# A change to a kernel

A Trainium2 kernel in Tile. Each change is traced through the code before it is run; then its result is given, and at the end why.

## The inputs

From the reference program:

~~~python
D_MODEL = 1024
BATCH = 1
SEQ = 512
DEPTH = 2
MEM_TOKENS = 256
N_BRANCH = 4
BRANCH_DIM = 512
CONV_DIM = 512
CONV_WIDTH = 3
DSA_HEADS = 8
DSA_HEAD_DIM = 64
IDX_HEADS = 8
IDX_DIM = 64
TOPK_MAX = 256
Q_BLOCK = 128
HG_HEADS = 4
HG_DK = 128
HG_DV = 128
HG_CHUNK = 64
MEM_HEADS = 4
MEM_HEAD_DIM = 128
ROPE_THETA = 500000.0
ROT_DIM = DSA_HEAD_DIM // 4
FFN_DIM = ((8 * D_MODEL // 3 + 255) // 256) * 256
EPS = 1e-6
SPLIT_SIZES = (CONV_DIM, CONV_DIM, CONV_DIM,
               DSA_HEADS * DSA_HEAD_DIM, DSA_HEAD_DIM, DSA_HEAD_DIM,
               IDX_HEADS * IDX_DIM, IDX_DIM, IDX_HEADS,
               HG_HEADS * HG_DK, HG_HEADS * HG_DK, HG_HEADS * HG_DV, HG_HEADS * HG_DV,
               MEM_HEADS * MEM_HEAD_DIM,
               N_BRANCH * D_MODEL)
IN_COLS = sum(SPLIT_SIZES)
kernel_name = 'hybrid_gated_conv_dsa_hgrn2_mem'
_drawn_inputs = setup_inputs
def setup_inputs(seed: int = 0) -> dict:
    key = jax.random.key(seed)
    ks = jax.random.split(key, 20)
    f32 = jnp.float32
    def nrm(k, shape, scale):
        return jax.random.normal(k, shape, f32) * scale
    def gain(k, shape):
        return 1.0 + 0.02 * jax.random.normal(k, shape, f32)
    return {
        'x': nrm(ks[0], (BATCH, SEQ, D_MODEL), 1.0),
        'mem': nrm(ks[1], (BATCH, MEM_TOKENS, D_MODEL), 1.0),
        'positions': jnp.broadcast_to(jnp.arange(SEQ, dtype=jnp.int32), (BATCH, SEQ)),
        'norm_mix': gain(ks[2], (DEPTH, D_MODEL)),
        'w_in': nrm(ks[3], (DEPTH, D_MODEL, IN_COLS), D_MODEL ** -0.5),
        'conv_w': nrm(ks[4], (DEPTH, CONV_WIDTH, CONV_DIM), CONV_WIDTH ** -0.5),
        'dsa_q_norm': gain(ks[5], (DEPTH, DSA_HEAD_DIM)),
        'dsa_k_norm': gain(ks[6], (DEPTH, DSA_HEAD_DIM)),
        'hgrn_lower_bounds': nrm(ks[7], (DEPTH, HG_HEADS * HG_DK), 0.5),
        'hgrn_out_norm': gain(ks[8], (DEPTH, HG_DV)),
        'mem_norm': gain(ks[9], (D_MODEL,)),
        'mem_w_kv': nrm(ks[10], (DEPTH, D_MODEL, 2 * MEM_HEADS * MEM_HEAD_DIM), D_MODEL ** -0.5),
        'mem_q_norm': gain(ks[11], (DEPTH, MEM_HEAD_DIM)),
        'mem_k_norm': gain(ks[12], (DEPTH, MEM_HEAD_DIM)),
        'w_lift': nrm(ks[13], (DEPTH, N_BRANCH, BRANCH_DIM, D_MODEL), BRANCH_DIM ** -0.5),
        'w_out': nrm(ks[14], (DEPTH, D_MODEL, D_MODEL), D_MODEL ** -0.5),
        'norm_ffn': gain(ks[15], (DEPTH, D_MODEL)),
        'ffn_w_up': nrm(ks[16], (DEPTH, D_MODEL, 2 * FFN_DIM), D_MODEL ** -0.5),
        'ffn_w_down': nrm(ks[17], (DEPTH, FFN_DIM, D_MODEL), FFN_DIM ** -0.5),
    }
def setup_inputs(seed=0):
    import zlib
    import numpy as np
    out = dict(_drawn_inputs(seed))
    spreads = {}
    factors = {'dsa_q_norm': 8.0,
     'dsa_k_norm': 8.0,
     'hgrn_lower_bounds': 4.192,
     'hgrn_out_norm': 5.98,
     'mem_norm': 8.0,
     'mem_q_norm': 8.0,
     'mem_k_norm': 8.0,
     'norm_ffn': 2.704}
    for name, (base, spread) in spreads.items():
        noise = np.random.default_rng([zlib.crc32(name.encode()), seed]).standard_normal(out[name].shape)
        drawn = base * np.exp(spread * noise) if base else spread * noise
        out[name] = __import__('jax').numpy.asarray(drawn.astype(out[name].dtype))
    for name, factor in factors.items():
        out[name] = (out[name] * factor).astype(out[name].dtype)
    return out
~~~

## The kernel

This version passes the check below. Parts that the changes do not touch are left out, as marked.

~~~python
import math
from contextlib import ExitStack
from itertools import chain
import numpy as np
import concourse.bass as bass
import concourse.tile as tile
from concourse import mybir
from concourse.masks import make_identity
from concourse._compat import with_exitstack
F32 = mybir.dt.float32
F32R = mybir.dt.float32r
I32 = mybir.dt.int32
# ... lines 13 to 16 left out
PSUM = bass.MemoryType.PSUM
P = 128
S = 512
NT = S // P
D = 1024
KD = D // P
DEPTH = 2
MEM = 256
HD = 64
ROT = 16
TOPK = 128
CH = 64
NCH = S // CH
FF = 2816
EPS = 1e-6
ROPE_THETA = 500000.0
C_AX, C_AB, C_AC, C_DQ, C_DK, C_IQ, C_IK = 0, 512, 1024, 1536, 2048, 2176, 2688
C_GQ, C_GF, C_GI, C_GG, C_MQ, C_GATE = 2760, 3272, 3784, 4296, 4808, 5320
REPL = -3.0e38
NONC = -2.0e38
OFF = -1.0e30
AHEAD = 3000
EARLY = ["mmbcmmbmmbsccsmmcsssmsccbmb", "mnmbmmbmmcbsccsmmcsssmsccbmb"]
MM_BUFS = 3
TR_BUFS = 3
# ... lines 42 to 48 stand in the diff
MV_BUFS, MP_BUFS = 1, 3
R1, R2 = 6, 3
def pieces(value, bits, count):
    out, rest = [], value
    for _ in range(count):
        e = math.floor(math.log2(rest))
        q = 2.0 ** (e - bits + 1)
        c = math.floor(rest / q) * q
        out.append(c)
        rest -= c
    return out + [float(np.float32(rest))]
@with_exitstack
def hybrid_trunk(ctx: ExitStack, tc: tile.TileContext, x, mem, positions, norm_mix, w_in, conv_w,
                 dsa_q_norm, dsa_k_norm, hgrn_lower_bounds, hgrn_out_norm, mem_norm, mem_w_kv,
                 mem_q_norm, mem_k_norm, w_lift, w_out, norm_ffn, ffn_w_up, ffn_w_down, out):
    nc = tc.nc
    act, dve, pe, pool = nc.scalar, nc.vector, nc.tensor, nc.gpsimd
    consts = ctx.enter_context(tc.tile_pool(name="consts", bufs=1))
    start = ctx.enter_context(ExitStack())
    state = ctx.enter_context(tc.tile_pool(name="state", bufs=1))
    wpool = ctx.enter_context(tc.tile_pool(name="weights", bufs=2))
    pmm = ctx.enter_context(tc.tile_pool(name="pmm", bufs=MM_BUFS, space=PSUM))
    pat = ctx.enter_context(tc.tile_pool(name="pat", bufs=2, space=PSUM))
    sp = start.enter_context(tc.tile_pool(name="start", bufs=1))
    order = mybir.DependencyInfo(mybir.DependencyClass.NoSync, mybir.DependencyReason.DATA)
# ... lines 74 to 77 left out
    def A(dst, src, func, **kw):
        name = tables.get(func)
        if name is not None and name != table["set"]:
            load = act.preload_act_table_set(name)
            for u in table["users"]:
                tc.add_manual_dep(load.ins, u.name, order, reason="table set")
            table.update(set=name, load=load.ins, users=[])
        i = act.activation(dst, src, func, **kw)
        if name is not None:
            tc.add_manual_dep(i.ins, table["load"].name, order, reason="table set")
            table["users"].append(i.ins)
        return i
    def mm_ps():
        return pmm.tile([P, 512], F32, name="mm")
    def at_ps():
        return pat.tile([P, 512], F32, name="at", bufs=AT_BUFS)
    def tr_ps():
        return pat.tile([P, 512], F32, name="tr", bufs=TR_BUFS)
    def f(ap):
        return ap.bitcast(F32)
# ... lines 98 to 124 left out
    ps = tr_ps()
    for _ in range(WARM):
# ... lines 127 to 130 left out
    for lo, src in ((0, norm_mix.rearrange("l (c p) -> (l c) p", p=P)),
                    (16, norm_ffn.rearrange("l (c p) -> (l c) p", p=P))):
        nc.scalar.dma_start(rows[lo:lo + src.shape[0], :], src)
# ... lines 134 to 136 left out
    for hf in range(2):
        c = slice(hf * D // 2, (hf + 1) * D // 2)
        nc.sync.dma_start(mem_in[:, :, c], mem[0][:, c].rearrange("(t p) d -> p t d", p=P))
    prm_m = consts.tile([P, KD], F32, name="prm_m")
    ps = tr_ps()
# ... lines 142 to 145 left out
    def parameters():
        ps = tr_ps()
# ... lines 148 to 159 left out
    for lo, src in ((74, mem_q_norm), (76, mem_k_norm), (40, conv_w.rearrange("l w (c p) -> (l w c) p", p=P)),
                    (64, hgrn_lower_bounds.rearrange("l (c p) -> (l c) p", p=P)), (72, hgrn_out_norm)):
        nc.gpsimd.dma_start(rows[lo - 8:lo - 8 + src.shape[0], :], src)
    gq_raw, gq_b, gk_b = [], [], []
    for l in range(DEPTH):
        a = sp.tile([P, HD], F32, name=f"gq_raw{l}")
        nc.gpsimd.dma_start(a, bass.AP(tensor=dsa_q_norm.tensor, offset=dsa_q_norm.offset + l * HD,
                                       ap=[[0, P], [1, HD]]))
        gq_raw.append(a)
        b = consts.tile([P, HD], F32, name=f"gk{l}")
        nc.gpsimd.dma_start(b, bass.AP(tensor=dsa_k_norm.tensor, offset=dsa_k_norm.offset + l * HD,
                                       ap=[[0, P], [1, HD]]))
        gk_b.append(b)
    def rstd(dst, ms, y, a):
        i = A(y, ms, AF.Ln, bias=eps[:, 0:1])
        A(y, y, AF.Exp, scale=-0.5, bias=half[:, 0:1])
        A(a, y, AF.Square, scale=2.0)
        dve.scalar_tensor_tensor(a, ms, EPS, a, op0=OP.add, op1=OP.mult)
        dve.scalar_tensor_tensor(dst, a, 3.0, y, op0=OP.subtract, op1=OP.mult, reverse0=True)
        return i
    def rstd_into(dst, ms, scratch, n):
        return rstd(dst, ms, scratch(n), scratch(n))
    def small(n, name="small", bufs=12):
        return consts.tile([P, 8], F32, name=name, bufs=bufs)[:, :n]
    def sigmoid(dst, z, e):
        A(e, z, AF.Abs)
        A(e, e, AF.Exp, scale=-1.0)
# ... lines 187 to 193 stand in the diff
            self.parts = []
            for k in range(0, kt, self.step):
                e = min(kt, k + self.step)
                m = (e - k) * n
# ... lines 198 to 204 stand in the diff
                with tc.high_priority(offset=AHEAD):
                    i = A(hi, raw, AF.Copy)
                    while behind:
                        tc.add_manual_dep(i.ins, behind.pop().ins.name, order, reason="accumulators first")
                    dve.tensor_sub(lo, raw, f(hi))
                    while after_hi:
                        tc.add_manual_dep(after_hi.pop().ins, i.ins.name, order, reason="weights first")
                self.parts.append((range(k, e), hi, lo))
        def at(self, k):
            hi, lo = self.parts[k // self.step][1:]
            return hi[:, k % self.step, :], lo[:, k % self.step, :]
        def tile(self, k, j):
            hi, lo = self.at(k)
            return hi[:, j * P:(j + 1) * P], lo[:, j * P:(j + 1) * P]
    def wchunk(src, kt, n):
        return Chunk(src, kt, n)
    def pair(a, k, s=slice(None)):
        return a[0][:, k, s], a[1][:, k, s]
    def features(w, a, js, k0=0, kt=None, pss=None, made=None, late_lo=False):
        kt = w.kt if kt is None else kt
        pss = [mm_ps() for _ in js] if pss is None else pss
        for ks, _, _ in w.parts:
            for part in range(2) if late_lo and not ks[0] else (None,):
                for j, ps in zip(js, pss):
                    for k in ks:
                        last = mm3(ps, w.tile(k, j), pair(a, k0 + k), k0 + k == 0, k0 + k == kt - 1, part=part)[-1]
# ... lines 231 to 239 stand in the diff
        for w in ws:
            for ks, _, _ in w.parts:
                for t, ps in enumerate(pss):
                    for k in ks:
                        mm3(ps, pair(a, k0 + k, slice(t * P, (t + 1) * P)), w.at(k), k0 + k == 0, k0 + k == kt - 1)
            k0 += w.kt
    def mm3(ps, a, b, first, last, more=False, part=None):
        ah, al = a
        bh, bl = b
        made = []
        if part != 1:
            made += [pe.matmul(ps, ah, bh, start=first, stop=False, skip_group_check=more),
                     pe.matmul(ps, ah, bl, start=False, stop=False, skip_group_check=more)]
        if part != 0:
            made += [pe.matmul(ps, al, bh, start=False, stop=last, skip_group_check=more)]
        return made
    x_dram = nc.dram_tensor("x_spill", [P, KD, S], F32, kind="Internal").ap()
    wu_dram = nc.dram_tensor("up_sums", [DEPTH, FF // 512, 4, P, 4, 512], F32, kind="Internal").ap()
    wt_dram = nc.dram_tensor("w_sums", [DEPTH, P, FF // 256, 4, 512], F32, kind="Internal").ap()
    xt_dram = nc.dram_tensor("x_tokens", [P, NT, D], F32, kind="Internal").ap()
    kv_dram = [nc.dram_tensor(f"kv{l}", [P, 4, 2, 2, MEM], F32, kind="Internal").ap() for l in range(DEPTH)]
    def new_h():
        return (state.tile([P, KD, S], F32R, name="h_hi", bufs=1),
                state.tile([P, KD, S], F32R, name="h_lo", bufs=1))
    def h_chunk(h, ssq, c, gain, xs):
        A(h[0][:, c, :], xs, AF.Copy, scale=gain)
        dve.scalar_tensor_tensor(h[1][:, c, :], xs, gain, f(h[0][:, c, :]), op0=OP.mult, op1=OP.subtract)
        if ssq is None:
# ... lines 268 to 278 left out
    def column_means(ps, ones, sq, hi, lo, scale=1.0):
# ... lines 280 to 283 left out
    def norm_feature(ssq):
        ps = tr_ps()
        norm_mms.extend(column_means(ps, ones_hr, ssq, *(scratch512(S).bitcast(F32R) for _ in range(2)), scale=P / D))
# ... lines 287 to 290 left out
    def norm_token(ssq):
        ps = tr_ps()
# ... lines 293 to 297 left out
    def steps(*gens):
        gens = list(gens)
        while gens:
            for g in list(gens):
                if next(g, gens) is gens:
# ... lines 303 to 307 left out
    def rope_tables():
# ... lines 309 to 311 left out
        ps = tr_ps()
# ... lines 313 to 323 left out
        def nearest(dst, src, scale):
            dve.tensor_scalar(dst, src, scale, None, op0=OP.mult)
# ... lines 326 to 331 left out
                dve.scalar_tensor_tensor(r, n, -c, r, op0=OP.mult, op1=OP.add)
        nearest(q, n, 0.25)
        dve.scalar_tensor_tensor(q, q, -4.0, n, op0=OP.mult, op1=OP.add)
        dve.scalar_tensor_tensor(qa, q, -1.0, q, op0=OP.mult, op1=OP.max)
        dve.tensor_mul(y2, r, r)
        for dst, top in ((sn, 9), (cs, 10)):
            dve.tensor_scalar(dst, y2, -1.0 / (top * (top - 1)), 1.0, op0=OP.mult, op1=OP.add)
            for k in range(top - 2, 1, -2):
                dve.tensor_mul(dst, dst, y2)
                dve.tensor_scalar(dst, dst, -1.0 / (k * (k - 1)), 1.0, op0=OP.mult, op1=OP.add)
        dve.tensor_mul(sn, sn, r)
        dve.tensor_scalar(n, qa, -1.0, 2.0, op0=OP.mult, op1=OP.add)
        dve.tensor_mul(q, q, n)
        dve.tensor_scalar(qa, qa, -1.0, 1.0, op0=OP.mult, op1=OP.add)
        for d, u, v, op in ((sin2, sn, cs, OP.add), (cos2, cs, sn, OP.subtract)):
            dve.tensor_mul(y2, u, qa)
            dve.tensor_mul(t1, v, q)
            dve.tensor_tensor(y2, y2, t1, op=op)
            for hf in range(2):
                dve.tensor_copy(d[:, :, hf * 8:hf * 8 + 8], y2.rearrange("p (a b) -> p a b", b=ROT // 2))
    h = new_h()
    mem_ss = small(2, name="mem_ss", bufs=1)
    mem_r = small(2, name="mem_r", bufs=1)
    mem_sq = sp.tile([P, D], F32, name="mem_sq")
    mt = (sp.tile([P, KD, MEM], F32R, name="mt_hi"), sp.tile([P, KD, MEM], F32R, name="mt_lo"))
# ... lines 357 to 363 stand in the diff
            if c == 2:
                behind.append(i)
            dve.scalar_tensor_tensor(mt[1][:, c, :], ps[:, :MEM], g_mem(c), f(mt[0][:, c, :]),
                                     op0=OP.mult, op1=OP.subtract)
        for t in range(2):
            sq = A(mem_sq, mem_in[:, t, :], AF.Square, scale=D ** -0.5, accum_out=mem_ss[:, t:t + 1])
            tc.add_manual_dep(sq.ins, i.ins.name, order, reason="operands first")
        rstd_into(mem_r, mem_ss, small, 2)
        dve.tensor_copy(mem_r4.rearrange("p (a b) -> p a b", b=2), mem_r[:, :, None].to_broadcast([P, 2, 2]))
        dve.tensor_mul(mem_r2, mem_r4, mem_r4)
    norms = []
    def first_h():
        xin = sp.tile([P, NT, D], F32, name="xin")
        xs = small(NT, "xs", 1)
        x_sq = sp.tile([P, D], F32, name="x_sq")
# ... lines 379 to 386 stand in the diff
            if hf == 0:
                yield
        rstd_into(r_t, xs, small, NT)
        ps = tr_ps()
        for t in range(NT):
            diag = sp.tile([P, P], F32, name="diag", bufs=2)
            dve.tensor_scalar(diag, ident, r_t[:, t:t + 1], float(P), op0=OP.mult, op1=OP.mult)
            pe.matmul(ps[:, t * P:(t + 1) * P], ones_h, diag, start=True, stop=True)
        A(r_b, ps, AF.Copy)
        norms.extend((r_t, r_b))
        xc = sp.tile([P, KD, S], F32, name="xc")
        for c in range(KD):
            ps = tr_ps()
            for t in range(NT):
                pe.transpose(ps[:, t * P:(t + 1) * P], xin[:, t, c * P:(c + 1) * P], ident)
            A(xc[:, c, :], ps, AF.Copy)
            h_chunk(h, None, c, g_mix(0, c), xc[:, c, :])
            if c % 2:
                yield
        nc.scalar.dma_start(x_dram, xc)
    def mem_kv(l):
        kv = sp.tile([P, 4, 2, 2, MEM], F32R, name="kv", bufs=1)
        for q in range(2):
# ... lines 410 to 418 stand in the diff
                for j in range(2):
                    sq = sp.tile([P, P], F32, name="mk_sq", bufs=2)
                    A(sq, ku[:, j, :], AF.Square, scale=P ** -0.5, accum_out=ms[:, 2 * t + j:2 * t + j + 1])
                kus.append(ku)
            dve.tensor_mul(ms, ms, mem_r2)
            rstd_into(r, ms, small, 4)
            dve.tensor_mul(r, r, mem_r4)
            for t in range(2):
                for j in range(2):
                    dve.tensor_scalar(kus[t][:, j, :], kus[t][:, j, :], r[:, 2 * t + j:2 * t + j + 1], None, op0=OP.mult)
            for j in range(2):
                ps = tr_ps()[:, :MEM]
                for t in range(2):
                    pe.transpose(ps[:, t * P:(t + 1) * P], kus[t][:, j, :], ident)
                hi, lo = kv[:, 2 * q + j, 0, 0, :], kv[:, 2 * q + j, 0, 1, :]
                A(hi, ps, AF.Copy, scale=col(76 + l))
                dve.scalar_tensor_tensor(lo, ps, col(76 + l), f(hi), op0=OP.mult, op1=OP.subtract)
            nc.scalar.dma_start(kv_dram[l][:, 2 * q:2 * q + 2, 0], f(kv[:, 2 * q:2 * q + 2, 0]))
            yield
        for q in range(2):
            w = wchunk(mem_w_kv[l][:, 512 + q * 256:512 + (q + 1) * 256], KD, 256)
            for t in range(2):
                ps = mm_ps()[:, :256]
                tokens(w, mt, t, ps)
# ... lines 443 to 454 left out
    for _ in chain(kv0, h0):
# ... lines 456 to 469 left out
    mx, e0, e1, sm, z0 = (small(H4) for _ in range(5))
# ... lines 471 to 489 left out
    def mixer(l, h, norms, cm):
# ... lines 491 to 504 left out
        def lift(n, y, merged, last=None):
            def gates(m):
                gw = wchunk(w_in[l][:, C_GATE + n * D + m * P:C_GATE + n * D + (m + 2) * P], KD, 256)
                gs = [gate_tile()[:, :S] for _ in range(2)]
                made = first_gates if n == 0 and m == 0 else None
                for g, ps in zip(gs, features(gw, h, (0, 1), made=made, late_lo=made is not None)):
# ... lines 511 to 516 left out
            for m in range(0, KD, 2):
# ... lines 518 to 523 left out
                for i in range(2):
# ... lines 525 to 531 left out
                    if last is not None:
                        last(m + i)
                yield
        def pool_(name, side="right"):
            return tc.tile_pool(name=name, bufs=1, side=side, reuse_waits="tile")
        def run(*gens):
            gens = list(gens)
            while gens:
                for g in list(gens):
                    if next(g, gens) is gens:
                        gens.remove(g)
        def script(steps, gens):
            for c in steps:
                next(gens[c], None)
            for name, g in gens.items():
                if name != "s":
                    for _ in g:
                        pass
        def weave(main, back, ratio):
            for _ in main:
                for _ in range(ratio):
                    next(back, None)
            for _ in back:
                pass
        def conv_branch(y):
            for c2 in range(2):
# ... lines 558 to 567 left out
                for j, ps in enumerate(features(w, h, (0, 1))):
# ... lines 569 to 579 left out
                for j, ps in enumerate(features(w, h, (0, 1))):
# ... lines 581 to 586 left out
        def mem_branch(mp, y_m):
            r2 = small(NT, "r2", 1)
            dve.tensor_mul(r2, r_t, r_t)
            for q in range(2):
# ... lines 591 to 596 left out
                qgs, rss, made = [], [], []
                pqs = features(w, h, (0, 1), made=made)
                while norm_mms:
                    tc.add_manual_dep(norm_mms.pop().ins, made[-1].ins.name, order, reason="products first")
                for j, pq in enumerate(pqs):
# ... lines 602 to 608 left out
                    pm = tr_ps()
# ... lines 610 to 618 left out
                for j in range(2):
# ... lines 620 to 622 left out
                    for hf in range(2):
                        ps = at_ps()
                        for i in range(2):
                            s = slice((2 * hf + i) * P, (2 * hf + i + 1) * P)
# ... lines 627 to 631 left out
                        dve.tensor_mul(mx, mx, rs[:, 2 * hf:2 * hf + 2])
                        prs = []
                        for i in range(2):
                            p = mp.tile([P, MEM], F32, name="mprob", bufs=MP_BUFS)
                            A(p, ps[:, i * MEM:(i + 1) * MEM], AF.Exp, bias=mx[:, i:i + 1],
                              scale=rs[:, 2 * hf + i:2 * hf + i + 1], accum_out=sm[:, i:i + 1])
                            prs.append(p)
                        dve.reciprocal(sm, sm)
                        pp = tr_ps()
                        for i, p in enumerate(prs):
# ... lines 642 to 648 left out
                        py = at_ps()[:, :2 * P]
                        for b in range(2):
                            d = slice(b * P, (b + 1) * P)
                            mm3(py, (v[:, 0, d], v[:, 1, d]), (ph[:, b, :], pl[:, b, :]), b == 0, b == 1)
                        d = slice(hf * 2 * P, (hf + 1) * 2 * P)
# ... lines 654 to 656 left out
        def values(hv):
            ws = [wchunk(w_in[l][k0 * P:(k0 + 4) * P, C_GI:C_GI + 512], 4, 512) for k0 in (0, 4)]
            pss = [mm_ps() for _ in range(MM_BUFS)] + [tr_ps()]
            tokens_wide(ws, h, KD, pss)
            for t, ps in enumerate(pss):
                with tc.high_priority(offset=AHEAD):
                    i = A(hv[:, t, :], ps, AF.Copy, scale=r_t[:, t:t + 1])
                (after_hi if t else behind).append(i)
            yield
        with pool_("dsa") as dp:
# ... lines 667 to 671 left out
            def dots(ps, q, k, hh, t, n):
                s = slice(t * P, (t + 1) * P)
                return [pe.matmul(ps, q[:, hh, s], k[0][:, :n], start=True, stop=False),
                        pe.matmul(ps, q[:, hh, s], k[1][:, :n], start=False, stop=True)]
            def attend(t, dp2, y_b):
                n = (t + 1) * P
                s = slice(t * P, (t + 1) * P)
                pts = []
                for q in range(2):
                    probs = []
                    for i in range(4):
                        ps = at_ps()[:, :n]
# ... lines 684 to 696 left out
                    for b in range(t + 1):
                        pp = tr_ps()
# ... lines 699 to 706 left out
                pv = tr_ps()
                for q, pt in enumerate(pts):
                    c = slice(q * 2 * P, (q + 1) * 2 * P)
                    for b in range(t + 1):
                        for e in range(2):
                            i = pe.matmul(pv[e * HD:(e + 1) * HD, c], vt[:, b, :], pt[:, b, e * 2 * P:(e + 1) * 2 * P],
                                          start=b == 0, stop=b == t)
                            if q == 0 and b == 0:
                                tc.add_manual_dep(i.ins, turn.ins.name, order, reason="turns first")
                                tc.add_manual_dep(i.ins, copied[max(t - 1, 0)].ins.name, sync, reason="values together")
# ... lines 717 to 721 left out
            with pool_("idx") as ip:
# ... lines 723 to 726 left out
                def rope(u, heads, t):
# ... lines 728 to 734 left out
                    hf = ROT // 2
                    dve.tensor_sub(v[:, :, 0:hf], a[:, :, 0:hf], b[:, :, hf:])
                    dve.tensor_add(v[:, :, hf:], a[:, :, hf:], b[:, :, 0:hf])
# ... lines 738 to 746 left out
                def heads_T(dst, h0, u, heads, t):
                    ps = tr_ps()[:, :heads * HD]
# ... lines 749 to 751 left out
                    s = slice(t * P, (t + 1) * P)
                    for e in range(2):
                        d = dst[:, h0 + e:h0 + heads:2, s]
                        src = ps[e * HD:(e + 1) * HD]
                        A(d[0:HD], src, AF.Copy)
                        dve.tensor_sub(d[HD:P], src, f(d[0:HD]))
# ... lines 758 to 762 left out
                def twin(ps, t, c0, norm, dst):
# ... lines 764 to 770 left out
                    ps = tr_ps()[:, :P]
                    pe.transpose(ps, u.rearrange("p a b -> p (a b)"), ident)
                    s = slice(t * P, (t + 1) * P)
# ... lines 774 to 798 left out
                def select(t):
                    n = (t + 1) * P
                    score = ip.tile([P, S], F32, name="score", bufs=1)[:, :n]
                    for hh in range(8):
                        ps = at_ps()[:, :n]
# ... lines 804 to 820 left out
                def projections():
                    for c0, n, handle in ((C_DK, 256, c_kv), (C_DK + 256, 256, c_iq), (C_DK + 512, 200, c_last),
                                          (C_DQ, 256, c_q(0)), (C_DQ + 256, 256, c_q(1))):
                        w = wchunk(w_in[l][:, c0:c0 + n], KD, n)
                        for t in range(NT):
                            ps = mm_ps()[:, :n]
                            tokens(w, h, t, ps)
# ... lines 828 to 839 left out
            with pool_("att", "left") as dp2:
                first_gates, first_dots = [], []
                weave(chain(values(hv), lift(0, y_a, merged)), chain(*(attend(t, dp2, y_b) for t in range(NT))), R2)
                for i in first_dots:
                    tc.add_manual_dep(i.ins, first_gates[0].ins.name, order, reason="gates first")
        with pool_("hgrn") as hp:
# ... lines 846 to 860 left out
            def logits():
                for q in range(2):
                    for nm, base in (("zf", C_GF), ("zq", C_GQ), ("zg", C_GG)):
                        w = wchunk(w_in[l][:, base + q * 256:base + (q + 1) * 256], KD, 256)
                        for j, ps in enumerate(features(w, h, (0, 1))):
# ... lines 866 to 869 left out
            def head(hh):
# ... lines 871 to 874 left out
                c = slice(hh, hh + 1)
# ... lines 876 to 919 left out
                pa = at_ps()
                for t in range(NT):
                    s = slice(t * P, (t + 1) * P)
# ... lines 923 to 928 left out
                pk = tr_ps()
# ... lines 930 to 934 left out
                pu = tr_ps()
# ... lines 936 to 945 left out
                po = at_ps()
                for t in range(NT):
                    s = slice(t * P, (t + 1) * P)
# ... lines 949 to 956 left out
                pm = tr_ps()
# ... lines 958 to 985 left out
    def residual(xT, w2d, a, kt, cols, h2, ssq2, gain, turn=None):
        def turned(m):
            ps = tr_ps()
# ... lines 989 to 992 left out
        for m0 in range(0, KD, cols // P):
            w = wchunk(w2d[:, m0 * P:m0 * P + cols], kt, cols)
            pss = [mm_ps() for _ in range(cols // P)]
            for js in ([range(cols // P)] if m0 + cols // P < KD else [[j] for j in range(cols // P)]):
                features(w, a, js, 0, kt, [pss[j] for j in js])
            for j in range(cols // P):
                m = m0 + j
                dve.tensor_add(xT[:, m, :], xT[:, m, :], pss[j])
                h_chunk(h2, ssq2, m, gain(m), xT[:, m, :])
                if turn is None:
# ... lines 1003 to 1005 left out
    class Pairs:
        def __init__(self, tiles):
            self.tiles = tiles
        def __getitem__(self, at):
            _, k, s = at
            return self.tiles[k // 2][:, k % 2 * 2:k % 2 * 2 + 2, :].rearrange("p a b -> p (a b)")[:, s]
    def add_down(x_chunk, w2d, a, kt, acc, h2, ssq2, gain):
        def turned(m, xc):
            ps = tr_ps()
# ... lines 1015 to 1017 left out
        for m0 in range(0, KD, 2):
            w = wchunk(w2d[:, m0 * P:(m0 + 2) * P], kt, 256)
            xs = [x_chunk(m0 + j) for j in range(2)]
            pss = [mm_ps() for _ in range(2)]
            if m0:
                for j, xc in enumerate(xs):
                    turned(m0 + j, xc)
            for js in ([range(2)] if m0 + 2 < KD else [[0], [1]]):
                features(w, a, js, 0, kt, [pss[j] for j in js])
            if not m0:
                for j, xc in enumerate(xs):
                    turned(m0 + j, xc)
            for j, xc in enumerate(xs):
                m = m0 + j
                i = dve.tensor_add(xc, xc, pss[j])
# ... lines 1033 to 1038 left out
    C1, C2 = slice(512, 1024), slice(0, 512)
    def raw_tile(fp, turn=[0, None]):
        if turn[1] is not fp:
            turn[:] = 0, fp
        turn[0] += 1
        if turn[0] in (5, 6) or turn[0] > 6 and turn[0] % 3 == 0:
            return fp.tile([P, 2, 512], F32, name="w_raw7", bufs=2)
        return wpool.tile([P, 1024], F32, name="w_raw", bufs=RAW_BUFS).rearrange("p (k n) -> p k n", n=512)
    def follow(i, earlier):
        for e in earlier:
            tc.add_manual_dep(i.ins, e.ins.name, order, reason="additions first")
    first_split = []
    def follow_all(later, i):
        for e in later:
            tc.add_manual_dep(e.ins, i.ins.name, order, reason="weights first")
    def split(raw, earlier=()):
        n = raw.shape[1]
        hi, lo = (wpool.tile([P, 2, 512], F32R, name=nm, bufs=W_BUFS)[:, :n, :] for nm in ("w_hi", "w_lo"))
        with tc.high_priority(offset=AHEAD):
            two = A(hi, raw, AF.Copy), dve.tensor_sub(lo, raw, f(hi))
            follow(two[1], earlier)
            if first_split:
                for i, e in zip(first_split.pop(), two):
# ... lines 1062 to 1064 left out
    def weight_sums(l, gate):
        last = [gate]
        def move(dst, src, **kw):
            i = nc.gpsimd.dma_start(dst, src, **kw)
            tc.add_manual_dep(i.ins, last[0].ins.name, sync, reason="one by one")
            last[0] = i
        def four(sums, b11, b21, b12, b22):
            t3, t1, t2, t4 = sums
            for dst, one, two in ((t1, b11, b12), (t2, t1, b22), (t4, t2, b21), (t3, b12, b22)):
                for d, x in zip(dst, one):
                    move(d, x)
                for d, x in zip(dst, two):
                    move(d, x, accum_op=OP.add)
        def up_sums(n):
            def block(e, g):
                c = g * FF + n * 512
                b = ffn_w_up[l][e * 512:(e + 1) * 512, c:c + 512].rearrange("(k p) n -> p k n", p=P)
                return b[:, 0:2, :], b[:, 2:4, :]
            four([(wu_dram[l, n, j][:, 0:2, :], wu_dram[l, n, j][:, 2:4, :]) for j in range(4)], *(block(e, g) for g in range(2) for e in range(2)))
        rows = ffn_w_down[l].rearrange("(i e p) n -> p i e n", e=2, p=P)
        def down_sums(*i):
            i = slice(*i)
            four([(wt_dram[l, :, i, j],) for j in range(4)], *((rows[:, i, e, c],) for c in (C1, C2) for e in range(2)))
        up_sums(0)
        down_sums(0, 2)
        down_sums(10, 11)
        up_sums(1)
        up_sums(2)
        down_sums(2, 4)
        down_sums(4, 6)
        up_sums(3)
        up_sums(4)
# ... lines 1097 to 1109 stand in the diff
            A(h_, src, AF.Copy)
            dve.tensor_sub(l_, src, f(h_))
        put(A11, 1, g0[:, :HALF])
        put(A12, 2, g1)
        s2, s1 = g0[:, :HALF], g0[:, HALF:]
        dve.tensor_sub(s1, g1[:, HALF:], s1)
        dve.scalar_tensor_tensor(s2, s1, -1.0, s2, op0=OP.mult, op1=OP.subtract)
        both = g1.rearrange("p (a b) -> p a b", b=HALF)
        dve.scalar_tensor_tensor(both, both, -1.0, s2[:, None, :].to_broadcast([P, 2, HALF]),
                                 op0=OP.mult, op1=OP.subtract)
        put(S2, 2, g0)
        put(S4, 2, g1)
        return hi, lo
    def down(fp, w2d, sums, idx, ops, evict, final, turns):
        n = len(ops)
        b0 = mm_ps()
        ba, bb, bc = [mm_ps(), mm_ps()], [b0, tr_ps()], [at_ps(), at_ps()]
        def prod(bank, i, o, b, start, stop, more=False, tiles=(0, 1)):
            hi, lo = ops[i]
            made = []
            for t in tiles:
                s = slice(t * P, (t + 1) * P)
                made += mm3(bank[t], (hi[:, o, s], lo[:, o, s]), b, start, stop, more)
            return made
        def load(*srcs):
            raw = raw_tile(fp)[:, :sum(x.shape[1] for x in srcs), :]
            k = 0
            for x in srcs:
                nc.sync.dma_start(raw[:, k:k + x.shape[1], :], x)
                k += x.shape[1]
            return raw
        rows = w2d.rearrange("(i e p) n -> p i e n", e=2, p=P)
        for i in range(n):
# ... lines 1143 to 1152 stand in the diff
            if len(two) == 2 and two[0][0] == two[1][0]:
                srcs = [sums[:, idx[two[0][0]], SUM1 + two[0][1]:SUM1 + two[0][1] + 2]]
            else:
                srcs = [sums[:, idx[i], SUM1 + k:SUM1 + k + 1] for i, k in two]
            done += split(load(*srcs), added if b > 3 else ())
            for j in range(n):
                if b < 3 * j + 3 <= b + 2:
                    q5, q6, q4 = done[3 * j:3 * j + 3]
                    todo = [(bc, S1, q5, j == 0, False), (ba, S2, q6, False, True), (bb, A22, q4, j == 0, False)]
                    for bank, o, p, first, more in ([todo[1], todo[0], todo[2]] if j == n - 1 else todo):
                        prod(bank, j, o, p, first, j == n - 1, more)
        added = evict(ba, 0, C2) + evict(bc, 2, C2)
        if n != 3:
            later = added + evict(bb, 2, C1)
        late = []
        for k in range(n):
            p7, p3 = split(load(sums[:, idx[k], SUM3:SUM3 + 1], rows[:, idx[k], 1:2, C2]),
                           later if n > 3 and k > 1 else added if k else ())
            if n == 3 and k == 2:
                evict(bb, 2, C1)
            main = prod(ba, k, S3, p7, False, k == n - 1, True)
            late.append((bc, k, S4, p3, False, k == n - 1, True))
            if k < n - (3 if final else 2):
                prod(*late.pop(0))
        for q, t in [(q, t) for t in range(2) for q in late] if final else [(q, t) for q in late for t in range(2)]:
            for i in prod(*q, tiles=(t,)):
                follow(i, main[-1:])
        evict(ba, 2, C2, True)
        evict(ba, 2, C1, True)
        evict(bc, 0, C2, True, True)
    def left_sums(fp, h):
        raw = fp.tile([P, NT, D], F32, name="acc").rearrange("p a b -> p (a b)").rearrange("p (k s) -> p k s", s=S)
        adds = [dve.tensor_add(raw[:, k:k + 2, :], f(h[0][:, k:k + 2, :]), f(h[1][:, k:k + 2, :])) for k in range(0, KD, 2)]
        g0, g1 = raw[:, 0:4, :], raw[:, 4:8, :]
# ... lines 1187 to 1189 left out
        hs = [fp.tile([P, 12, HALF], F32R, name=nm) for nm in ("hs_hi", "hs_lo")]
        h1 = [fp.tile([P, 7, HALF], F32R, name=nm, bufs=N_OPS)[:, 0:4, :] for nm in ("a_hi", "a_lo")]
        def put(o, src):
            A(o[0], src, AF.Copy)
            dve.tensor_sub(o[1], src, f(o[0]))
# ... lines 1195 to 1201 left out
    def ffn(l, h, ssq):
# ... lines 1203 to 1208 left out
        with tc.tile_pool(name="ffn", bufs=1, reuse_waits="tile") as fp:
            def x_chunk(m):
                xc = fp.tile([P, S], F32, name="fu", bufs=4)
# ... lines 1212 to 1215 left out
            hs, h1, adds = left_sums(fp, h)
# ... lines 1217 to 1221 left out
            def product(bank, o, src, first):
                for e in range(2):
                    raw = raw_tile(fp)
                    nc.sync.dma_start(raw, src[:, 2 * e:2 * e + 2, :])
                    w = split(raw)
                    for t, ps in enumerate(bank):
                        for j in range(2):
                            k = 2 * e + j
                            a = [where[o](x, k)[:, t * P:(t + 1) * P] for x in lefts]
                            i = mm3(ps, a, w[j], first and k == 0, k == 3, not first)[0]
                            while t and last_turn:
                                tc.add_manual_dep(i.ins, last_turn.pop().ins.name, order, reason="turns first")
            def up_set(n, between=None, later=None):
# ... lines 1235 to 1238 left out
                b0 = mm_ps()
                ba, bb = [mm_ps(), mm_ps()], [b0, tr_ps()]
# ... lines 1241 to 1244 left out
                def copies(bank, name, bufs):
                    ts = [fp.tile([P, 512], F32, name=name, bufs=bufs) for _ in bank]
# ... lines 1247 to 1249 left out
                product(ba, A11, block(0, 0), True)
                g = copies(ba, "fg", 2)
                if n == 0:
                    first_split.extend((((), adds[2:]), (after_split[mark:] + copied, adds[1:2])))
                product(bb, A12, block(1, 0), True)
                with now():
                    for t in range(2):
                        dve.tensor_add(g[t], g[t], bb[t])
                        A(g[t], g[t], AF.Silu, scale=r_t[:, t:t + 1])
                if between is not None:
                    between()
                bc = [at_ps(), at_ps()]
                product(ba, S2, sums[SUM2], False)
                v = copies(ba, "fu", 4)
                product(bc, S1, sums[SUM1], True)
                u = copies(bc, "fu", 4)
                product(ba, S3, sums[SUM3], False)
                with now():
                    for t in range(2):
                        dve.tensor_add(u[t], u[t], ba[t])
                if later is not None:
                    later()
                product(bc, S4, block(1, 1), False)
                with now():
                    for t in range(2):
                        dve.tensor_add(v[t], v[t], bc[t])
                        dve.scalar_tensor_tensor(v[t], v[t], nr_t[:, t:t + 1], g[t], op0=OP.mult, op1=OP.mult)
                product(ba, A22, sums[SUM4], False)
                with now():
                    for t in range(2):
                        z = fp.tile([P, 512], F32, name="fg", bufs=2)
                        A(z, ba[t], AF.Silu, scale=r_t[:, 2 + t:3 + t])
                        dve.scalar_tensor_tensor(u[t], u[t], nr_t[:, 2 + t:3 + t], z, op0=OP.mult, op1=OP.mult)
                return v + u
            def up_wide(bank):
                c = FF // 512 * 512
                w = wchunk(w_up.rearrange("(k p) (g c) -> p k g c", p=P, g=2)[:, :, :, c:c + 2 * P], KD, 512)
                us = [fp.tile([P, NT, P], F32, name="fu", bufs=4) for _ in range(2)]
                tokens_wide([w], h, KD, bank)
                with tc.high_priority(offset=2 * AHEAD):
                    for t, ps in enumerate(bank):
                        for j, u in enumerate(us):
# ... lines 1292 to 1295 left out
            turns = []
            def turned(us, j, name="fx", bufs=2):
                ps = tr_ps()
                turns.extend(pe.transpose(ps[:, t * P:(t + 1) * P], us[t][:, j * P:(j + 1) * P], ident) for t in range(NT))
                g = fp.tile([P, S], F32, name=name, bufs=bufs)
                A(g, ps, AF.Copy)
                return g
            def pairs_of(us, plain, names=("fx", "fx")):
                gs = [[turned(us, 2 * i + j, names[i]) for j in range(2)] for i in range(2)] if names[1] != names[0] else None
                return [operands(fp, *(gs[i] if gs else (turned(us, 2 * i + j) for j in range(2))), plain, N_OPS)
# ... lines 1306 to 1308 left out
            def narrow_block():
                us = up_wide([at_ps(), at_ps(), tr_ps(), tr_ps()])
                narrow.append(operands(fp, turned(us[0], 0, "fy", 1), turned(us[1], 0), False, N_OPS))
            touched = {(t, c.start) for t in (0, 2) for c in (C1, C2)} if last else set()
            def new_acc():
                nonlocal acc
                acc = fp.tile([P, NT, D], F32, name="acc")
                if last:
                    x_in(0)
            for part, idx in enumerate(((10, 0, 1), (2, 3, 4, 5), (6, 7, 8, 9))):
                if part == 0:
# ... lines 1320 to 1322 left out
                    ops = narrow + pairs_of(us, False, ("fx", "fg"))
                else:
                    if part == 1:
                        for e in range(2):
                            A(h[e][:, 0:4, HALF:], f(h1[e]), AF.Copy)
                        where[S1] = lambda x, k: x[0][:, k, HALF:]
                    ops = pairs_of(up_set(2 * part - 1), False)
                    us = up_set(2 * part)
                    turns.clear()
                    ops += pairs_of(us, part == 2 and not last, ("fx", "fg"))
                final = last and part == 2
                def evict(bank, t0, cols, done=False, tail=False):
                    tail = final and tail
                    adds = []
                    with tc.high_priority(offset=2 * AHEAD):
                        if (t0, cols.start) not in touched:
                            touched.add((t0, cols.start))
                            for t, ps in enumerate(bank):
                                A(acc[:, t0 + t, cols], ps, AF.Copy, scale=-1.0 if cols is C2 else 1.0)
                            return adds
                        for t, ps in enumerate(bank):
                            for w in (slice(0, 256), slice(256, 512)) if tail else (slice(0, 512),):
                                c = slice(cols.start + w.start, cols.start + w.stop)
                                d = acc[:, t0 + t, c]
                                adds.append((dve.tensor_sub if cols is C2 else dve.tensor_add)(d, d, ps[:, w]))
                                if final and done:
                                    q = nc.scalar if tail and w.start else nc.sync if t0 or tail else nc.gpsimd
# ... lines 1350 to 1356 stand in the diff
            add_down(x_chunk, ffn_w_down[l][idx[n] * 256:(idx[-1] + 1) * 256, :], [Pairs(t) for t in zip(*ops[n:])],
                     2 * len(ops[n:]), acc, h2, ssq2, lambda c: g_mix(l + 1, c))
            return h2, ssq2
    for l in range(DEPTH):
        with ExitStack() as ctx_mix:
            h, ssq = mixer(l, h, (lambda: (norm_token(ssq), lambda: norm_feature(ssq))) if l else (lambda: norms), ctx_mix)
        h, ssq = ffn(l, h, ssq)
_INS = ['x', 'mem', 'positions', 'norm_mix', 'w_in', 'conv_w', 'dsa_q_norm', 'dsa_k_norm',
        'hgrn_lower_bounds', 'hgrn_out_norm', 'mem_norm', 'mem_w_kv', 'mem_q_norm', 'mem_k_norm',
        'w_lift', 'w_out', 'norm_ffn', 'ffn_w_up', 'ffn_w_down']
_OUTS = [((1, 512, 1024), 'float32')]
def kernel(**inputs):
    import numpy as _np
    import concourse.bacc as _bacc
    import concourse.tile as _tile
    from concourse import mybir as _mybir
    from concourse.bass_utils import run_bass_kernel_spmd as _run
    nc = _bacc.Bacc("TRN2", target_bir_lowering=False, num_devices=1)
    arrays, args = {}, []
    for name in _INS:
        a = _np.ascontiguousarray(inputs[name])
        arrays[f"in_{name}_dram"] = a
        args.append(nc.dram_tensor(f"in_{name}_dram", a.shape, _mybir.dt.from_np(a.dtype), kind="ExternalInput").ap())
    for i, (shape, dtype) in enumerate(_OUTS):
# ... lines 1381 to 1387 left out
~~~

## The check

Each version is built for the chip and then run in the instruction-level simulator with its race detector on. The run must end, and the outputs must be finite and agree with the reference within bounds. A version can fail by a data race, a semaphore race, a deadlock, NaN or inf, wrong values, a read of memory that it has not written, or a refusal by the build. The simulator fills memory that was never written with NaN and refuses most reads of bytes that still belong to an earlier tile. Tile gives a tile its slot at its first write; tiles of one tag take their slots in the order in which the code first writes them, while other ready work may be reordered; a deadlock over slots is found when the kernel is built.

## Change 1, to the kernel above

~~~diff
--- before.py
+++ after.py
@@ -42,7 +42,7 @@
 AT_BUFS = 2
 HB = 2
 HG = ["zzzHHlHHzzzHlHHHll", "zzzHHHHlzzzHHHHlll"]
-WARM = 12
+WARM = 9
 LOOK = ["0010", "0010"]
 N_OPS = 4
 W_BUFS, RAW_BUFS, G_BUFS, PT_BUFS, PR_BUFS = 3, 4, 4, 2, 5
@@ -187,7 +187,7 @@
         A(e, e, AF.Ln, bias=one[:, 0:1])
         dve.scalar_tensor_tensor(e, z, 0.0, e, op0=OP.min, op1=OP.subtract)
         A(dst, e, AF.Exp)
-    behind, after_hi = [], []
+    behind, after_hi, loaded = [], [], [None]
     class Chunk:
         def __init__(self, src, kt, n):
             self.kt, self.step = kt, min(kt, 1024 // n)
@@ -198,7 +198,7 @@
                 raw, hi, lo = (wpool.tile([P, 1024], dt, name=nm, bufs=b)[:, :m].rearrange("p (k n) -> p k n", n=n)
                                for nm, dt, b in (("w_raw", F32, RAW_BUFS), ("w_hi", F32R, W_BUFS), ("w_lo", F32R, W_BUFS)))
                 if len(src.shape) == 2:
-                    nc.sync.dma_start(raw, src[k * P:e * P].rearrange("(k p) n -> p k n", p=P))
+                    loaded[0] = nc.sync.dma_start(raw, src[k * P:e * P].rearrange("(k p) n -> p k n", p=P))
                 else:
                     for g in range(2):
                         nc.sync.dma_start(raw.rearrange("p k (g c) -> p k g c", g=2)[:, :, g, :], src[:, k:e, g, :])
@@ -231,9 +231,9 @@
             if made is not None:
                 made.append(last)
         return pss
-    def tokens(w, a, t, ps, k0=0, kt=None):
+    def tokens(w, a, t, ps, k0=0, kt=None, first=0):
         kt = w.kt if kt is None else kt
-        for k in range(k0, k0 + w.kt):
+        for k in range(k0 + first, k0 + w.kt):
             mm3(ps, pair(a, k, slice(t * P, (t + 1) * P)), w.at(k - k0), k == 0, k == kt - 1)
     def tokens_wide(ws, a, kt, pss):
         k0 = 0
@@ -357,7 +357,7 @@
     mem_r2, mem_r4 = small(4, name="mem_r2", bufs=1), small(4, name="mem_r4", bufs=1)
     def mem_in_T():
         for c in range(KD):
-            ps = tr_ps()
+            ps = at_ps() if c in (2, 4) else tr_ps()
             for t in range(2):
                 pe.transpose(ps[:, t * P:(t + 1) * P], mem_in[:, t, c * P:(c + 1) * P], ident)
             i = A(mt[0][:, c, :], ps[:, :MEM], AF.Copy, scale=g_mem(c))
@@ -379,8 +379,10 @@
         r_t = small(NT, "rstd_t", 2)
         r_b = state.tile([P, S], F32, name="rstd", bufs=1)
         for hf in range(2):
-            nc.sync.dma_start(xin[:, 2 * hf:2 * hf + 2, :],
-                              x[0, hf * 2 * P:(hf + 1) * 2 * P, :].rearrange("(t p) d -> p t d", p=P))
+            i = nc.sync.dma_start(xin[:, 2 * hf:2 * hf + 2, :],
+                                  x[0, hf * 2 * P:(hf + 1) * 2 * P, :].rearrange("(t p) d -> p t d", p=P))
+            if hf:
+                tc.add_manual_dep(i.ins, loaded[0].ins.name, order, reason="weights first")
             for t in range(2 * hf, 2 * hf + 2):
                 dve.scalar_tensor_tensor(x_sq, xin[:, t, :], 1.0 / D, xin[:, t, :], op0=OP.mult, op1=OP.mult,
                                          accum_out=xs[:, t:t + 1])
@@ -410,9 +412,17 @@
             w = wchunk(mem_w_kv[l][:, q * 256:(q + 1) * 256], KD, 256)
             kus = []
             ms, r = small(4), small(4, "mk_r", 2)
-            for t in range(2):
-                ps = mm_ps()[:, :256]
-                tokens(w, mt, t, ps)
+            pss = [mm_ps()[:, :256] for _ in range(2)]
+            if l == 0 and q == 0:
+                for low in range(2):
+                    for t, ps in enumerate(pss):
+                        s = slice(t * P, (t + 1) * P)
+                        for k in w.parts[0][0]:
+                            (ah, al), (bh, bl) = pair(mt, k, s), w.at(k)
+                            for a, b in ((ah, bl),) if low else ((ah, bh), (al, bh)):
+                                pe.matmul(ps, a, b, start=k == 0 and a is ah and not low, stop=False)
+            for t, ps in enumerate(pss):
+                tokens(w, mt, t, ps, first=4 if l == 0 and q == 0 else 0)
                 ku = sp.tile([P, 2, P], F32, name="ku", bufs=3)
                 with tc.high_priority(offset=AHEAD):
                     A(ku.rearrange("p a b -> p (a b)"), ps, AF.Copy)
@@ -1097,13 +1107,14 @@
         down_sums(6, 8)
         if l == DEPTH - 1:
             down_sums(8, 10)
+    plain_low = []
     def operands(fp, g0, g1, plain, n_ops):
         hi, lo = (fp.tile([P, 7, HALF], F32R, name=nm, bufs=n_ops) for nm in ("a_hi", "a_lo"))
         if plain:
             for o, g in ((0, g0), (2, g1)):
                 h_, l_ = (x[:, o:o + 2, :].rearrange("p a b -> p (a b)") for x in (hi, lo))
                 A(h_, g, AF.Copy)
-                dve.tensor_sub(l_, g, f(h_))
+                plain_low[:] = [dve.tensor_sub(l_, g, f(h_))]
             return hi, lo
         def put(o, n, src):
             h_, l_ = (x[:, o:o + n, :].rearrange("p a b -> p (a b)") for x in (hi, lo))
@@ -1143,10 +1154,14 @@
             p1, p2 = split(load(rows[:, idx[i], :, C1]))
             todo = [(ba, i, A11, p1, i == 0, i == n - 1), (bb, i, A12, p2, i == 0, i == n - 1)]
             made = [prod(*x) for x in (todo[::-1] if i == 0 and n == 3 else todo)]
-            if i == 1:
-                for t in turns:
+            if i == 0 and n == 3:
+                tc.add_manual_dep(turns[-NT].ins, made[0][-1].ins.name, order, reason="products first")
+            if i == 1 and n == 4:
+                for t in turns[:2 * NT]:
                     tc.add_manual_dep(made[0][0].ins, t.ins.name, order, reason="turns first")
         added = evict(ba, 0, C1) + evict(bb, 0, C1, True)
+        while plain_low and added:
+            tc.add_manual_dep(plain_low.pop().ins, added[-1].ins.name, order, reason="additions first")
         done = []
         for b in range(0, 3 * n, 2):
             two = [divmod(x, 3) for x in range(b, min(b + 2, 3 * n))]
@@ -1350,7 +1365,7 @@
                                     q.dma_start(out[0][(t0 + t) * P:(t0 + t + 1) * P, c], d)
                     return adds
                 n = 2 if part == 2 and not last else len(idx)
-                down(fp, ffn_w_down[l], wt_dram[l], idx[:n], ops[:n], evict, final, turns[:2 * NT] if n == 4 else ())
+                down(fp, ffn_w_down[l], wt_dram[l], idx[:n], ops[:n], evict, final, turns)
             if last:
                 return None, None
             h2, ssq2 = new_h(), new_ssq()
~~~

### Trace

1. The hunks in order.
- `WARM` goes from 12 to 9: trip count of the warm-up loop on one `tr` tile.
- `loaded = [None]` is added, and `Chunk` stores its 2-D weight DMA in it.
- `tokens` gains `first`, which shifts the start of `k`.
- `mem_in_T` takes tag `at` for c = 2, 4, and tag `tr` otherwise.
- `first_h` orders the second `xin` DMA after `loaded[0]`.
- `mem_kv` makes both `mm` tiles first. For l = 0, q = 0 it issues k = 0..3 by hand.
- `operands` records the last plain `tensor_sub` in `plain_low`.
- `down` gains two conditional PE edges and one DVE edge.
- The call of `down` passes all of `turns`.

2. `WARM`. The loop body is left out. The printed lines show no reader of that `ps`, which is rebound at the next `ps = tr_ps()`.

3. `mem_in_T` tags. c = 0, 1, 3, 5, 6, 7 take `tr` (3 slots) and c = 2, 4 take `at` (`AT_BUFS = 2`). Each tile is written by two transposes into columns 0..255 and read as `ps[:, :MEM]`, MEM = 256. PSUM holds 3 + 2 + 3 = 8 banks, and the tag `at` already exists with the same shape, so nothing grows. Both `at` tiles are the first of their tag and find free slots.

4. `loaded[0]`. Is it still `None` when used? It is read only at hf = 1, after the `yield` at hf = 0. The printed driver line is `for _ in chain(kv0, h0):`, which by itself drains `kv0` before it resumes `h0`, and `mem_kv` starts with `wchunk` on a 2-D source. The lines that step the generators before the chain are left out. From the chain line, a weight DMA exists when the second half of `first_h` runs.
Direction: the calls with reason "weights first" elsewhere put the waiting instruction first, so the `xin` DMA follows the weight DMA. Can that weight DMA depend on the second `xin` half? It needs a `w_raw` slot, freed by splits that need `w_hi` slots, freed by `mem_kv` matmuls on `mt`. None of these read `xin`, so no cycle forms.

5. `mem_kv`, l = 0, q = 0. `step = min(8, 1024 // 256) = 4`, so `w.parts[0][0]` is `range(0, 4)` and `first=4` continues at k = 4..7. Per tile t the hand loop issues, for low = 0, (ah, bh) and (al, bh) for k = 0..3, and for low = 1, (ah, bl) for k = 0..3. These are the 12 products that `mm3` would make.
`start` is true for k = 0, `a is ah`, low = 0: the first matmul on each tile. For (al, bh) `a is ah` is false. In `tokens`, `k == 0` never holds for k ≥ 4, and `stop` falls at k = 7.
Do the two open groups clear each other's bits? The Trainium skill, "PSUM — Partial Sum Buffer", states that a first matmul clears bits over its own bank only. The tiles are separate `mm` slots of a whole bank each. Shapes are [128,128] against [128,256], and dtypes match `mm3`.

6. Slots in `mem_kv`. Two of three `mm` slots are live together. The write order is pss[0], then pss[1]. For other (l, q) the tiles are only declared early and are first written in `tokens` in t order. `ku` reads `ps` after k = 7 of its tile.

7. Part 0 of `ffn`, n = 3. Previously `turns` was `()` here. `turns` now holds all transposes so far, ending with `pairs_of(us, False, ("fx", "fg"))`: g00, g01 into `fx`, g10, g11 into `fg`. `turns[-NT]` is the first transpose of g11. At i = 0, `todo[::-1]` makes `made[0]` the `bb` product (ops[0] = narrow, A12), so g11's transpose waits for the last matmul of that product.

8. Does that product depend on g11? `bb = [b0, tr_ps()]`, so `bb[1]` is a `tr` tile, and `made[0][-1]` is the t = 1 matmul into it. It cannot come before the first write of `bb[1]`, which is the first t = 1 matmul of the same product at i = 0.
In code order the `tr` tiles are first written as g00's `ps`, g01's, g10's, g11's, and then `bb[1]` in `down`. `turns[-NT]` is `pe.transpose(ps[:, 0:P], ...)`, the first write of g11's `ps`.

9. Tiles of one tag are first written in the order in which the code writes them. That gives first write of g11's `ps` before first write of `bb[1]`. The accumulation on `bb[1]` gives its first write before `made[0][-1]`. The new edge gives `made[0][-1]` before `turns[-NT]`. The three together close a loop.
Is `turns[-NT]` really g11's first write? `turned` extends `turns` by NT = 4 transposes per call, t = 0 first, and `gs` is built in order i = 0, 1, j = 0, 1. The lines of part 0 before `ops = narrow + pairs_of(...)` are left out, but that assignment is last before `down`. If the list ended on another `turned` call, it would still be a `tr` tile written before `down` in code. Free slots do not help: three `tr` slots would suffice, but the order within the tag is the obstacle.

10. One point weakens step 9. The tile `bb[1]` is written by the product whatever the value of `todo` order, so no printed line removes it from the loop. Had the edge pointed at a t = 0 matmul, only the `mm` tile `b0` would be involved. With `[-1]` it is t = 1, `tiles=(0, 1)`. The loop stands on the stated rule for tags.

11. Parts 1 and 2, n = 4. `turns[:2 * NT]` moves inside `down` with the same slice. In part 1 and in part 2 of the last layer the edges equal the old ones. For n = 2, part 2 of layer 0, neither branch fires, as with the old `()`.

12. `plain_low`. It is filled only in part 2 of layer 0, where `plain` is true. It ends with the `tensor_sub` for (2, g1) of ops[3]. `down` has n = 2 and uses ops[0], ops[1]. The `added` instructions read `ba` and `bb` from those operands. The delayed sub reads an `fg` tile and writes `a_lo` of ops[3], read only in `add_down`. `a_lo` has `N_OPS` = 4 slots for four operands, and its first write is the earlier (0, g0) sub. No tag order is crossed, and `added` is non-empty since the columns were touched in part 0.

13. Weighing. The reordered accumulation, the tag swap, the DMA edge and the DVE edge close on printed lines. The "products first" edge in part 0 asks a later-written `tr` tile, `bb[1]`, to be written before g11's `tr` tile, against the order of first writes within a tag. It arises in layer 0 regardless of timing and would be met when the kernel is built. The forecast is a deadlock found by the build. The remaining doubt is whether an explicit edge is allowed to change the order of first writes.

Verdict before the run: it deadlocks (chance of passing: 42 in 100).

### Result

The version deadlocked.

~~~text
DeadlockException: Deadlock detected!
Tile w_raw7_7942 (needed by I-7943, InstDMACopy from kernel.py::1149) is waiting for a slot of tag 'w_raw7' (without tag= or offset=, a tile's tag is its name) of pool 'ffn' (bufs=2); all of that tag's slots are held by w_raw7_7834, w_raw7_7889.
Tile w_hi_7836 (needed by I-7838, InstActivation from kernel.py::85) is waiting for a slot of tag 'w_hi' (without tag= or offset=, a tile's tag is its name) of pool 'weights' (bufs=3); all of that tag's slots are held by w_hi_7778, w_hi_7796, w_hi_7814.
Tile w_raw_7955 (needed by I-7956, InstDMACopy from kernel.py::1149) is waiting for a slot of tag 'w_raw' (without tag= or offset=, a tile's tag is its name) of pool 'weights' (bufs=4); all of that tag's slots are held by w_raw_7840, w_raw_7865, w_raw_7895, w_raw_7923.
If the tiles on a line above must be live at the same time, raise bufs= for their tag or give some of them another tag.
  line 1398, in kernel: with _tile.TileContext(nc, schedule_with_timeline_sim=True) as tc:
~~~

## Trying a fix

Step 9 found this loop. `w_hi_7778`, `w_hi_7796` and `w_hi_7814`, 18 numbers apart, are the first loop's three splits in `down` with n = 3, their products blocked; `w_hi_7836` and both raw tags queue behind them. The edge must start from a product outside tag `tr`.

~~~diff
--- before.py
+++ after.py
@@ -1156,5 +1156,5 @@
             made = [prod(*x) for x in (todo[::-1] if i == 0 and n == 3 else todo)]
             if i == 0 and n == 3:
-                tc.add_manual_dep(turns[-NT].ins, made[0][-1].ins.name, order, reason="products first")
+                tc.add_manual_dep(turns[-NT].ins, made[0][2].ins.name, order, reason="products first")
             if i == 1 and n == 4:
                 for t in turns[:2 * NT]:
~~~

`made[0][2]` is the last of the three t = 0 matmuls. It writes `b0`, an `mm` tile, from the narrow operand and the first split, neither of which reads g11. The transpose can follow it, and `bb[1]` then takes its `tr` turn. No slot or byte is added. The remaining risk is a left-out line that ties `b0` or the narrow block to g11, or a later fault that this build stop hid. Chance of passing: 85 in 100.

The patched version passed the check.

The message lists only tiles that wait for slots and names neither tag `tr` nor the edge, so the link to them rests on the code, the tile numbers and this pass. The pass confirms that the edge on the t = 1 matmul closed the loop; it does not prove each other hunk alone, and the patched version was not run on a chip. The patch cures the fault, giving up the order of g11's transpose behind the three t = 1 matmuls. "The edge must start from a product outside tag `tr`" is too strong: dropping the edge, or putting it on a later transpose of g11's tile than the first, would break this loop too. Neither was run.

## Why change 1 failed

The rule that decides the case is the check's own: Tile first writes tiles of one tag in the order in which the code writes them. A manual edge adds to that order and does not replace it. Before the change, `down` got `()` as `turns` for n = 3 and had no "products first" edge, so `bb[1]` could simply follow the transposes.

On a chip. The build stops while the instructions are being ordered, so no program exists and nothing reaches a chip.

The trace in hindsight. Steps 8 and 9 decided the verdict and hold. Step 10 errs where it says that the product writes `bb[1]` whatever the `todo` order: without `todo[::-1]`, `made[0]` would be the `ba` product on `mm` tiles, and the edge would not touch `bb[1]`. Its other remark, that a t = 0 matmul involves only `b0`, is what the patched version uses, and that version passed.

The failing run settles the doubt of step 13: the edge did not change the order of first writes. Steps 2, 3, 4 and 9 rested partly on left-out lines: the warm-up body, earlier `at` tiles, the stepping of the generators, and the start of part 0. So step 13 goes too far where it says that the tag swap and the DMA edge close on printed lines. Step 1 errs where it says that `down` gains two conditional PE edges: the edges at `i == 1` stood before and only their condition and slice moved, so the edge for n = 3 alone is new. The remark that three `tr` slots would suffice was not tested by itself. The patched version keeps the hunks of steps 2 to 6, 11 and 12, and their pass together is borne out in the simulator only.

To carry over. When a change adds a manual edge that makes an earlier-written instruction wait for a later-written one, look up the tag of the tile each writes. If the first write of a tile is the waiting instruction or depends on it, and the awaited one writes, reads or otherwise depends on a later tile of the same tag, the edge closes a cycle.
